# A change to a kernel

A Trainium2 kernel in raw Bass. Each change is traced through the code before it is run; then its result is given, and at the end why.

## The inputs

From the reference program:

~~~python
D_MODEL = 2048
BATCH = 1
SEQ = 256
DEPTH = 2
HEAD_DIM = 128
ATTN_WIDTH = D_MODEL // 2
N_HEADS_A = ATTN_WIDTH // HEAD_DIM
IDX_HEADS = 16
IDX_DIM = 64
INDEX_TOPK = 256
Q_BLOCK = 128
REL_BUCKETS = 32
REL_MAX_DIST = 128
CONV_CH = D_MODEL // 2
CONV_WIDTH = 31
POOL_WINDOWS = (2, 4, 8, 16)
POOL_GROUPS = len(POOL_WINDOWS)
POOL_CH = D_MODEL // POOL_GROUPS
N_GROUPS = 4
EXPERTS_PER_GROUP = 4
N_EXPERTS = N_GROUPS * EXPERTS_PER_GROUP
EXPERT_FF = D_MODEL // 4
INNER_TOPK = 2
IN_SPLITS = (ATTN_WIDTH, HEAD_DIM, HEAD_DIM, IDX_HEADS * IDX_DIM, IDX_DIM, IDX_HEADS, 2 * CONV_CH)
IN_WIDTH = sum(IN_SPLITS)
MIX_WIDTH = ATTN_WIDTH + CONV_CH
N_EVEN = (DEPTH + 1) // 2
N_ODD = DEPTH // 2
NORM_EPS = 1e-6
kernel_name = "dsa_conformer_pool_hmoe_hybrid"
_drawn_inputs = setup_inputs
def setup_inputs(seed: int = 0) -> dict:
    key = jax.random.key(seed)
    ks = jax.random.split(key, 24)
    def nrm(k, shape, scale):
        return jax.random.normal(k, shape, jnp.float32) * scale
    def gain(k, shape):
        return 1.0 + 0.05 * jax.random.normal(k, shape, jnp.float32)
    return {
        "x": nrm(ks[0], (BATCH, SEQ, D_MODEL), 1.0),
        "rel_bias": nrm(ks[1], (REL_BUCKETS, N_HEADS_A), 0.5),
        "mix_norm_e": gain(ks[2], (N_EVEN, D_MODEL)),
        "w_in_e": nrm(ks[3], (N_EVEN, D_MODEL, IN_WIDTH), D_MODEL ** -0.5),
        "q_norm_e": gain(ks[4], (N_EVEN, HEAD_DIM)),
        "k_norm_e": gain(ks[5], (N_EVEN, HEAD_DIM)),
        "conv_w_e": nrm(ks[6], (N_EVEN, CONV_WIDTH, CONV_CH), CONV_WIDTH ** -0.5),
        "conv_b_e": nrm(ks[7], (N_EVEN, CONV_CH), 0.02),
        "conv_ln_g_e": gain(ks[8], (N_EVEN, CONV_CH)),
        "conv_ln_b_e": nrm(ks[9], (N_EVEN, CONV_CH), 0.02),
        "w_out_e": nrm(ks[10], (N_EVEN, MIX_WIDTH, D_MODEL), MIX_WIDTH ** -0.5),
        "mix_norm_o": gain(ks[11], (N_ODD, D_MODEL)),
        "pool_w_o": nrm(ks[12], (N_ODD, POOL_GROUPS, POOL_CH, POOL_CH), POOL_CH ** -0.5),
        "pool_scale_o": gain(ks[13], (N_ODD, D_MODEL)),
        "ffn_norm": gain(ks[14], (DEPTH, D_MODEL)),
        "router_group_w": nrm(ks[15], (DEPTH, D_MODEL, N_GROUPS), D_MODEL ** -0.5),
        "router_group_b": nrm(ks[16], (DEPTH, N_GROUPS), 0.01),
        "router_expert_w": nrm(ks[17], (DEPTH, D_MODEL, N_EXPERTS), D_MODEL ** -0.5),
        "router_expert_b": nrm(ks[18], (DEPTH, N_EXPERTS), 0.01),
        "w_gate": nrm(ks[19], (DEPTH, N_EXPERTS, D_MODEL, EXPERT_FF), D_MODEL ** -0.5),
        "w_up": nrm(ks[20], (DEPTH, N_EXPERTS, D_MODEL, EXPERT_FF), D_MODEL ** -0.5),
        "w_down": nrm(ks[21], (DEPTH, N_EXPERTS, EXPERT_FF, D_MODEL), EXPERT_FF ** -0.5),
    }
def setup_inputs(seed=0):
    import zlib
    import numpy as np
    out = dict(_drawn_inputs(seed))
    spreads = {}
    factors = {'q_norm_e': 2.822,
     'k_norm_e': 2.755,
     'conv_ln_b_e': 3.107,
     'router_group_b': 3.613,
     'router_expert_b': 4.706}
    for name, (base, spread) in spreads.items():
        noise = np.random.default_rng([zlib.crc32(name.encode()), seed]).standard_normal(out[name].shape)
        drawn = base * np.exp(spread * noise) if base else spread * noise
        out[name] = __import__('jax').numpy.asarray(drawn.astype(out[name].dtype))
    for name, factor in factors.items():
        out[name] = (out[name] * factor).astype(out[name].dtype)
    return out
~~~

## The kernel

This version passes the check below. Parts that the changes do not touch are left out, as marked.

~~~python
from contextlib import ExitStack
import numpy as np
import concourse.bass as bass
from concourse import mybir
ALU = mybir.AluOpType
ACT = mybir.ActivationFunctionType
F32 = mybir.dt.float32
I32 = mybir.dt.int32
F32R = mybir.dt.float32r
X = mybir.AxisListType.X
P = 128
D = 2048
SEQ = 256
NT = SEQ // P
KC = D // P
HEADS, HD = 8, 128
# ... lines 17 to 19 left out
TAPS, CCH = 31, 1024
CC = CCH // P
PAD = TAPS - 1
# ... lines 23 to 30 left out
Q0 = 0
K0 = 1024
IQ0 = 1280
IK0 = 2304
GA0 = 2384
GG0 = 3408
# ... lines 37 to 49 left out
NPASS = 2 * NG + 1
V_CB, V_LG, V_LB, V_QN, V_KN = 0, CC, 2 * CC, 3 * CC, 3 * CC + 1
V_ROWS = 3 * CC + 2
CW_ROWS = TAPS * CC
CW_HALF = CW_ROWS // 2
# ... lines 55 to 73 stand in the diff
def job_number(name):
    return sum(n not in STREAM_END and n not in DIRECT for n, _ in JOBS[:JOB_AT[name] + 1])
def owner_before(name, bank):
    before = [n for n, banks in JOBS[:JOB_AT[name]] if bank in banks]
    return before[-1] if before else None
# ... lines 79 to 83 left out
def build(nc, a):
    x_in, out = a["x"], a["out"]
    ctx = ExitStack()
    with ctx:
# ... lines 88 to 106 left out
        rstd = sb("rstd", [P, 4, NT])
# ... lines 108 to 110 left out
        before = const_sb[:, P:2 * P]
# ... lines 112 to 119 left out
        def cut(at, *shape):
            n = int(np.prod(shape))
            assert at + n <= WORK, (at, n)
            flat = work[:, at:at + n]
            if len(shape) == 2:
                flat = flat.rearrange("p (a b) -> p a b", b=shape[1])
            if len(shape) == 3:
                flat = flat.rearrange("p (a b c) -> p a b c", b=shape[1], c=shape[2])
            return flat, at + n
        STAGES = 3
        GAIN_AT = CC * (PAD + SEQ) + CC * SEQ
        gain, _ = cut(GAIN_AT, D)
        uT, o = cut(0, CC, PAD + SEQ)
        conv, o = cut(o, CC, SEQ)
# ... lines 134 to 145 left out
        hsq, o = cut(o, NT, HEADS)
        hms, o = cut(o, NT, HEADS)
        hrs, o = cut(o, NT, HEADS)
        smax, o = cut(o, NT, HEADS)
        ssum, o = cut(o, NT, HEADS)
        srec, o = cut(o, NT, HEADS)
# ... lines 152 to 158 stand in the diff
        rstd_conv = top8[:, 0, NT:2 * NT]
        rstd_diag = il_relu[:, 1, 0:SEQ].rearrange("p (t s) -> p t s", t=NT)
        vsq = iqT
        qn = xn[:, 0:NT * HEADS * HD].rearrange("p (t c) -> p t c", t=NT)
        qT = iqT
        pT0 = qn.rearrange("p t c -> p (t c)")[:, 0:HEADS * P]
# ... lines 165 to 169 left out
        attnT = xn[:, NT * HEADS * HD:].rearrange("p (h s) -> p h s", h=HEADS)
# ... lines 171 to 205 left out
        vec_rows = conv.rearrange("p a b -> p (a b)")[:, 0:3 * P].rearrange("p (a b) -> p a b", a=3)
        one_hot = conv.rearrange("p a b -> p (a b)")[0:BUCKETS, 512:1024]
        rel_sb = conv.rearrange("p a b -> p (a b)")[0:BUCKETS, 1024:1024 + HEADS]
        bias_row = conv.rearrange("p a b -> p (a b)")[0:HEADS, 1536:2048]
        npass_i = sb("npass_i", [P, 4], I32)
        window_i = sb("window_i", [P, 2 * NPASS], I32)
        ps = ctx.enter_context(nc.psum_tensor("ps", [P, 8, 512], F32))
        bias_dram = nc.dram_tensor("bias_dram", [HEADS, 512], F32, kind="Internal").ap()
        CHUNK_PAIRS = ((0, 1), (2, 3), (4, 5), (6, 7))
        CONV_TAPS = CC * TAPS
# ... lines 216 to 239 left out
        conv_step = sem("conv_step")
# ... lines 241 to 247 left out
        score_step = sem("score_step")
# ... lines 249 to 253 left out
        logit_step = sem("logit_step")
        exp_done = sem("exp_done")
        prob_step = sem("prob_step")
        prob_done = sem("prob_done")
# ... lines 258 to 260 left out
        ln_step = sem("ln_step")
# ... lines 262 to 283 left out
        squared = sem("squared")
# ... lines 285 to 296 left out
        def in_block(kq, col, n):
            return lambda slot: [(ring[:, slot, 0:4 * n].rearrange("p (k n) -> p k n", k=4),
                                  w_in[:, 4 * kq:4 * kq + 4, col:col + n])]
        def kvi_block(kq):
            def parts(slot):
                out = []
                for h in range(2):
                    rows = slice(4 * kq + 2 * h, 4 * kq + 2 * h + 2)
                    both = ring[:, slot, h * HALF:h * HALF + 2 * (KVW + IKW)].rearrange("p (k n) -> p k n", k=2)
                    out.append((both[:, :, 0:KVW], w_in[:, rows, K0:K0 + KVW]))
                    out.append((both[:, :, KVW:KVW + IKW], w_in[:, rows, IK0:IK0 + IKW]))
                return out
            return parts
        def out_block(cq, n):
# ... lines 311 to 317 stand in the diff
            mixer_blocks += [out_block(half + q, n) for n in range(4) for q in range(2)]
        NMIX = len(mixer_blocks)
        MOE0 = [NMIX, NMIX + ROUND + NG]
        POOL0 = NMIX + ROUND
# ... lines 322 to 350 left out
        heads_before = [0]
        for i in range(12):
            heads_before.append(heads_before[-1] + len(indexer_heads(i)[1]))
        def emptied(name):
            kind, i = name.rstrip("0123456789"), int(name[-1] if name[-1].isdigit() else 0)
            if name in ("il10", "il11"):
# ... lines 357 to 363 stand in the diff
            for cols, name in ((slice(0, NG), "group"), (slice(NG, 20), "expert")):
                eng.dma_start(router_w[:, :, cols], a[f"router_{name}_w"][l].rearrange("(p k) g -> p k g", k=KC)) \
                    .then_inc(router_in, 16)
                eng.dma_start(router_b[:, cols], a[f"router_{name}_b"][l:l + 1, :].partition_broadcast(P)) \
# ... lines 368 to 370 left out
        def _(sp):
# ... lines 372 to 374 left out
            def small_loads():
# ... lines 376 to 378 left out
                for at, src, n in ((V_CB, row("conv_b_e", CC), CC), (V_LG, row("conv_ln_g_e", CC), CC),
                                   (V_LB, row("conv_ln_b_e", CC), CC), (V_QN, a["q_norm_e"], 1),
                                   (V_KN, a["k_norm_e"], 1)):
                    sp.dma_start(vec_rows[at:at + n, 0, :], src).then_inc(rows_in, 16)
# ... lines 383 to 386 left out
            for b, parts in enumerate(mixer_blocks):
# ... lines 388 to 392 left out
                for dst, src in parts(s):
                    sp.dma_start(dst, src).then_inc(mixer_in[s], 16)
# ... lines 395 to 444 left out
        def _(pool):
            def root(i):
# ... lines 447 to 450 left out
                nc.gpsimd.tensor_tensor(rstd[:, i], meansq[:, i], minus_half[:, 0:NT], ALU.pow) \
                    .then_inc(rstd_done, 1)
            def head_root(n, dst, tmp, src, width):
                nc.gpsimd.tensor_scalar(tmp, src, 1.0 / HD, EPS, ALU.mult, ALU.add).then_inc(head_ms, 1)
# ... lines 455 to 465 left out
            pool.wait_ge(ln_step, 4)
# ... lines 467 to 471 left out
        def _(act):
            def copy(out, in_, scale=1.0):
                return nc.scalar.activation(out, in_, ACT.Copy, scale=scale)
# ... lines 475 to 484 left out
            def wait_job(name):
                wait_for_job(act, name)
            at = [0]
            def split_to(end):
                for u in range(at[0], end):
# ... lines 490 to 494 left out
                    copy(split_hi[:, u % SPLITS, 0:n], raw_half(b % RING, u % 2, n)).then_inc(mixer_hi, 1)
                at[0] = end
            def split_past(name, more):
                split_to(STREAM_END[name] + more)
            for q in range(8):
                t, kq = q // 4, q % 4
                act.wait_ge(xT_done, q + 1)
                copy(hT[0][:, 4 * kq:4 * kq + 4, t * P:(t + 1) * P],
# ... lines 503 to 512 stand in the diff
            copy(vec_sb[:, 0:V_LG], ps[:, 2, 0:V_LG])
            copy(vec_sb[:, V_LG:V_QN], ps[:, 2, V_LG:V_QN], 0.5)
            copy(vec_sb[:, V_QN:V_ROWS], ps[:, 2, V_QN:V_ROWS])
            copy(cw_sb[:], ps[:, 2, 64:64 + CW_ROWS], 0.5).then_inc(vec_out, 1)
            act.wait_ge(vec_done, 2)
            copy(bias_row, ps[0:HEADS, 3, :]).then_inc(vec_out, 1)
            act.wait_ge(vec_out, 2)
            act.dma_start(bias_dram, bias_row).then_inc(bias_stored, 16)
            split_past("a0", 4)
            act.wait_ge(bias_stored, 16)
            act.dma_start(bias_up, bass.AP(tensor=bias_dram.tensor, offset=0,
                                           ap=[[1, P], [512, HEADS], [1, SEQ]])).then_inc(bias_loaded, 16)
            split_past("g0", 3)
            gate_tanh(0)
            def flipped_out(i):
                wait_job(f"flip{i}")
                copy(bias_sb[:, 4 * i:4 * i + 4, :].rearrange("p h s -> p (h s)"),
                     ps[:, 2:4, :].rearrange("p b n -> p (b n)")).then_inc(bias_out, 1)
            split_past("g0", 6)
            flipped_out(0)
            split_past("kvi", 2)
            flipped_out(1)
            split_past("kvi", 3)
            wait_job("kvi")
            copy(v_sb, ps[:, 6:8, P:2 * P])
            for h in range(2):
                copy(ik2[:, :, h * ID:(h + 1) * ID], ps[:, 6:8, KVW:KVW + ID])
            copy(iw_sb, ps[:, 6:8, KVW + ID:KVW + IKW], IH ** -0.5 * ID ** -0.5).then_inc(kvi_out, 1)
# ... lines 541 to 544 left out
            split_past("kvi", 7)
            wait_job("kT")
            copy(kT, ps[:, 0, 0:SEQ], vec_sb[:, V_KN:V_KN + 1])
            copy(ikT, ps[:, 0, SEQ:2 * SEQ]).then_inc(kT_out, 1)
            def iq_copy(i):
                wait_job(f"iq{i}")
                first = BANKS[f"iq{i}"][0]
                copy(iqT[:, 4 * i:4 * i + 4, :].rearrange("p c s -> p (c s)"),
                     ps[:, first:first + 2, :].rearrange("p b n -> p (b n)")).then_inc(iq_out, 1)
            split_past("iq0", 2)
            iq_copy(0)
# ... lines 556 to 568 stand in the diff
                    nc.scalar.activation(qn[:, t, 512 * i:512 * i + 512], ps[:, BANKS[f"q{i}"][t], :], ACT.Square).then_inc(qsq_done, 1)
            def q_out(i):
                t, hq = i // 2, i % 2
                wait_job(f"qT{i}")
                copy(qT[:, 4 * hq:4 * hq + 4, t * P:(t + 1) * P],
                     ps[:, BANKS[f"qT{i}"][0], :].rearrange("p (h s) -> p h s", h=4),
# ... lines 575 to 595 stand in the diff
                copy(dst, ps[:, BANKS[f"pT{i}"][0], :]).then_inc(pT_out, 1)
            for i in range(4):
                t, hq = i // 2, i % 2
                wait_job(f"oT{i}")
                copy(attnT[:, 4 * hq:4 * hq + 4, t * P:(t + 1) * P],
                     ps[:, BANKS[f"oT{i}"][0], :].rearrange("p (h s) -> p h s", h=4)).then_inc(oT_out, 1)
            for h in range(2):
# ... lines 603 to 609 stand in the diff
            for j in range(4):
                act.wait_ge(ln_step, 5 + j)
                for c in (2 * j, 2 * j + 1):
                    last = nc.scalar.activation(conv[:, c, :], conv[:, c, :], ACT.Identity,
                                                scale=vec_sb[:, V_LG + c:V_LG + c + 1], bias=vec_sb[:, V_LB + c:V_LB + c + 1])
                last.then_inc(gained, 1)
                act.wait_ge(gained, j + 1)
                nc.scalar.activation(th_conv[:, 2 * j:2 * j + 2, :], conv[:, 2 * j:2 * j + 2, :], ACT.Tanh) \
# ... lines 618 to 622 left out
            split_to(STREAM_END["wc3"])
            def moe_act(l):
# ... lines 625 to 631 left out
                for q in range(0, 8, 2):
                    t, kq = q // 4, q % 4
                    act.wait_ge(xT_done, 8 * (1 + l) + q + 1)
                    copy(hT32[:, 4 * kq:4 * kq + 4, t * P:(t + 1) * P], ps[:, q, :].rearrange("p (k s) -> p k s", k=4)) \
                        .then_inc(xT_out, 1)
                def split(p, first, last):
                    for u in range(first, last):
# ... lines 639 to 642 left out
                        copy(split_hi[:, u % SPLITS, :], raw_half(moe_slot(l, u // 2), u % 2)).then_inc(m["hi"], 1)
# ... lines 644 to 648 left out
                def slots_hi(p, q, w):
                    if q == 0:
                        unit_done(act, l, p - 1, EPG - 1, "u")
                    copy(hgT[0][:, 4 * q:4 * q + 4, :], sorted_x[:, 4 * q:4 * q + 4, bass.ds(w, P)]).then_inc(m["slots_hi"], 1)
                for i in range(8):
# ... lines 654 to 656 left out
                    copy(sorted_x[:, two, :], both).then_inc(m["sorted_out"], 1)
                    copy(hgT[0][:, two, :], both[:, :, 0:P]).then_inc(m["slots_hi"], 1)
# ... lines 659 to 663 left out
                def y_hi():
                    for b in range(4):
                        copy(y[0][:, b * 512:(b + 1) * 512], ps[:, BANK_Y + b, :]).then_inc(m["y_hi"], 1)
                def one_pass(p, first_pass=False):
                    w = act.value_load(window_i[0:1, bass.ds(p + (l * NPASS + 1), 1)], min_val=0, max_val=P)
                    def turned(e):
                        act.wait_ge(m["actT_done"], p * EPG + (e + 1))
                        copy(actT[e % 2][0], ps[:, BANK_T, :].rearrange("p (k s) -> p k s", k=FC)).then_inc(m["actT_hi"], 1)
# ... lines 672 to 684 left out
                    copy(comb_slot, ps[:, BANK_T, NT * P:NT * P + EPG]).then_inc(m["misc_out"], 1)
# ... lines 686 to 717 left out
            for u in range(2 * NG):
                if u == SPLITS:
                    for i in range(8):
                        act.wait_ge(dT_done, i + 1)
                        copy(dT[0][:, 2 * i:2 * i + 2, :], ps[:, i, :].rearrange("p (c s) -> p c s", c=2)).then_inc(pooled_hi, 1)
# ... lines 723 to 726 left out
                copy(split_hi[:, u % SPLITS, :], raw_half((POOL0 + u // 2) % RING, u % 2)).then_inc(pool_hi, 1)
            moe_act(1)
        @block.vector
        def _(dve):
            tt = nc.vector.tensor_tensor
            ts = nc.vector.tensor_scalar
            stt = nc.vector.scalar_tensor_tensor
# ... lines 734 to 739 left out
            def norm(i, permuted):
# ... lines 741 to 747 left out
                for n in range(4):
                    t, h = (n // 2, n % 2) if permuted else (n % 2, n // 2)
                    dst, src, by = xn[:, t * D:(t + 1) * D], x_sb[:, t, :], next_gain if i == 3 else gain
                    if permuted:
                        half = slice(8 * h, 8 * h + 8)
                        dst = sorted_x[:, half, t * P:(t + 1) * P]
                        src, by = [z.rearrange("p (j k) -> p k j", k=KC)[:, half, :] for z in (src, by)]
                    else:
                        half = slice(h * D // 2, (h + 1) * D // 2)
                        dst, src, by = dst[:, half], src[:, half], by[:, half]
                    stt(out=dst, in0=src, scalar=rstd[:, i, t:t + 1], in1=by, op0=ALU.mult, op1=ALU.mult).then_inc(xn_done, 1)
            def low(dst, full, hi):
                return tt(dst, full, hi.bitcast(F32), ALU.subtract)
# ... lines 761 to 772 left out
            def wait_job(name):
                wait_for_job(dve, name)
# ... lines 775 to 779 left out
            def convolve(more):
                end = min(at[1] + more, taps_open[0])
                for n in range(at[1], end):
                    c, w = conv_ops[n]
                    tap = cw_sb[:, w * CC + c:w * CC + c + 1]
                    if w == 0:
                        ts(conv[:, c, :], uT[:, c, 0:SEQ], tap, vec_sb[:, V_CB + c:V_CB + c + 1], ALU.mult, ALU.add) \
                            .then_inc(conv_step, 1)
                    else:
                        dve.wait_ge(conv_step, n - 1)
                        stt(out=conv[:, c, :], in0=uT[:, c, w:w + SEQ], scalar=tap, in1=conv[:, c, :],
                            op0=ALU.mult, op1=ALU.add).then_inc(conv_step, 1)
                at[1] = end
            def split_to(end, taps=0):
                for u in range(at[0], end):
# ... lines 795 to 798 left out
                    convolve(taps)
                at[0] = end
            def split_past(name, more, taps=0):
                split_to(STREAM_END[name] + more, taps)
            def gated_input(i):
# ... lines 804 to 810 stand in the diff
                taps_open[0] += CONV_TAPS // 2
            def normalise_q(i):
                for t in range(NT):
                    dve.wait_ge(qsq_done, NT * i + t + 1)
                    nc.vector.tensor_reduce(hsq[:, t, 4 * i:4 * i + 4],
                                            qn[:, t, 512 * i:512 * i + 512].rearrange("p (h d) -> p h d", h=4),
                                            X, ALU.add).then_inc(hsq_done, 1)
                convolve(2)
                for t in range(NT):
                    dve.wait_ge(head_rs, 2 + NT * i + t)
                    r = hrs[:, t, 4 * i:4 * i + 4].unsqueeze(2).to_broadcast([P, 4, HD])
                    tt(qn[:, t, 512 * i:512 * i + 512].rearrange("p (h d) -> p h d", h=4),
                       ps[:, BANKS[f"q{i}"][t], :].rearrange("p (h d) -> p h d", h=4), r, ALU.mult).then_inc(qn_done, 1)
            nc.vector.memset(uT[:, :, 0:PAD], 0.0)
            split_past("g0", 3)
            dve.wait_ge(vec_out, 1)
            gated_input(0)
            split_past("kvi", 3, 2)
            wait_job("kvi")
            dve.wait_ge(kvi_out, 2)
            dve.wait_ge(head_rs, 1)
            for t in range(NT):
                ts(k_sb[:, t, :], ps[:, 6 + t, 0:P], ksq[:, 4 + t:5 + t], None, ALU.mult).then_inc(k_scaled, 1)
            split_past("iq1", 3, 3)
# ... lines 835 to 841 stand in the diff
                for m, h in enumerate(heads):
                    start = n in (0, IH)
                    if not start:
                        dve.wait_ge(score_step, n)
                    last = stt(out=score[:, t, 0:S], in0=il_relu[:, i % 2, m * S:(m + 1) * S], scalar=iw_sb[:, t, h:h + 1],
                               in1=causal[:, SEQ - S:SEQ] if start else score[:, t, 0:S], op0=ALU.mult, op1=ALU.add)
                    last.then_inc(score_step, 1)
                    n += 1
# ... lines 850 to 858 stand in the diff
                    if r:
                        dve.wait_ge(topk_step, n - 2)
                    nc.vector.max(top8[:, t, :], src[:, t, 0:S]).then_inc(topk_step, 1)
                    n += 1
# ... lines 863 to 905 stand in the diff
            def add_job(name):
# ... lines 907 to 923 stand in the diff
            for t in range(NT):
                ts(rstd_diag[:, t, :], ident, rstd_conv[:, t:t + 1], None, ALU.mult).then_inc(diag_done, 1)
            add_job("wa3")
            def scale_conv(j):
                if j == 0:
                    wait_job("rstd")
                two = conv[:, 2 * j:2 * j + 2, :]
                tt(two, two, ps[:, BANKS["rstd"][0], 0:SEQ].unsqueeze(1).to_broadcast([P, 2, SEQ]), ALU.mult).then_inc(ln_step, 1)
            def silu(j):
                dve.wait_ge(th_conv_done, j + 1)
                two = conv[:, 2 * j:2 * j + 2, :]
                stt(out=two, in0=th_conv[:, 2 * j:2 * j + 2, :], scalar=1.0, in1=two, op0=ALU.add, op1=ALU.mult) \
                    .then_inc(conv_done, 1)
            def lo_of_conv(j):
                dve.wait_ge(conv_hi, j + 1)
                two = slice(2 * j, 2 * j + 2)
                low(convT[1][:, two, :], conv[:, two, :], convT[0][:, two, :]).then_inc(conv_lo, 1)
# ... lines 941 to 952 left out
            for n in range(4):
                split_past(f"wc{n}", min(2, 4 * (3 - n)))
                if n == 0:
                    dve.wait_ge(x_added, 8)
                add_job(f"wc{n}")
            def moe_dve(l):
# ... lines 959 to 963 left out
                def split(p, first, last):
                    for u in range(first, last):
# ... lines 966 to 969 left out
                steps = [0]
                def chain(ins):
                    steps[0] += 1
                    ins.then_inc(m["route_step"], 1)
                    dve.wait_ge(m["route_step"], steps[0])
                def first_max(dst, src, val):
                    chain(nc.vector.tensor_reduce(val, src, X, ALU.max))
# ... lines 977 to 980 left out
                col = lambda i: stat[:, i, :].unsqueeze(2)
                dve.wait_ge(m["router_done"], 1)
                dve.wait_ge(router_in, 16 * 4 * (l + 1))
                src = ps[:, 2, 0:64].rearrange("p (t c) -> p t c", t=NT)[:, :, 0:20]
# ... lines 985 to 1056 left out
                def add_y(p, i):
# ... lines 1058 to 1060 left out
                    tt(cols, ps[:, BANK_Y + b, :], cols, ALU.add).then_inc(m["x_moved"], 1)
# ... lines 1062 to 1065 left out
                def one_pass(p, first_pass=False):
                    w = dve.value_load(window_i[0:1, bass.ds(p + (l * NPASS + 1), 1)], min_val=0, max_val=P)
                    def gate(e):
                        dve.wait_ge(m["th_gate_done"], p * EPG + (e + 1))
                        stt(out=gated[:, e % 2, :], in0=th_gate[:, e % 2, :], scalar=1.0, in1=ps[:, e % 2, :],
                            op0=ALU.add, op1=ALU.mult).then_inc(m["gated_done"], 1)
# ... lines 1072 to 1147 left out
            for i in range(8):
# ... lines 1149 to 1154 left out
                tt(mixed[:, i % 2, :], ps[:, i, :], scale_bc[:, g * 512:(g + 1) * 512], ALU.mult).then_inc(mix_step, 1)
                dve.wait_ge(mix_step, 2 * i + 1)
                cols = x_sb[:, t, g * 512:(g + 1) * 512]
                tt(cols, mixed[:, i % 2, :], cols, ALU.add).then_inc(mix_step, 1)
            moe_dve(1)
        @block.tensor
        def _(pe):
            mm = nc.tensor.matmul
# ... lines 1163 to 1166 left out
            def turn_vectors():
# ... lines 1168 to 1172 left out
                mm(ps[0:HEADS, 3, :], rel_sb, one_hot, start=True, stop=True).then_inc(vec_done, 1)
# ... lines 1174 to 1182 left out
            def start_job(name):
                for b in BANKS[name]:
                    if (owner := owner_before(name, b)) is not None:
                        signal, count = emptied(owner)
                        pe.wait_ge(signal, count)
# ... lines 1188 to 1203 left out
            def channels_job(name, between=lambda q: None):
                start_job(name)
                for q in range(8):
                    between(q)
                    w = next_unit(2, 512)
                    for k in range(2):
                        first, end = q == 0 and k == 0, q == 7 and k == 1
# ... lines 1211 to 1215 left out
            def tokens_job(name, between=lambda q: None):
                start_job(name)
                for q in range(8):
                    between(q)
                    w = next_unit(2, 512)
                    for k in range(2):
                        for t, b in enumerate(BANKS[name]):
                            last = product(ps[:, b, :], pick_parts(hT, ALL, 2 * q + k, slice(t * P, (t + 1) * P)),
                                           pick_parts(w, ALL, k), q == 0 and k == 0, q == 7 and k == 1)
                    last.then_inc(mixer_used, 1)
# ... lines 1226 to 1235 left out
            def out_job(name, parts, between=lambda q: None):
                start_job(name)
                for q in range(4):
                    between(q)
                    w = next_unit(2, 512)
                    for k in range(2):
                        for t, b in enumerate(BANKS[name]):
# ... lines 1243 to 1245 left out
            def direct_job(name, src, between=lambda q: None):
                start_job(name)
                for q in range(4):
                    between(q)
                    b = DIRECT0 + 2 * int(name[-1]) + q // 2
                    if q % 2 == 0:
                        pe.wait_ge(mixer_in[b % RING], mixer_landed(b))
                    w = raw_half(b % RING, q % 2).rearrange("p (k n) -> p k n", k=2)
                    for k in range(2):
                        for t, bank in enumerate(BANKS[name]):
                            last = mm(ps[:, bank, :], src[:, 2 * q + k, t * P:(t + 1) * P], w[:, k, :],
                                      start=q == 0 and k == 0, stop=q == 3 and k == 1)
                    if q % 2:
                        last.then_inc(direct_used, 1)
# ... lines 1260 to 1267 left out
            def flip_bias(i):
# ... lines 1269 to 1271 left out
                for c in range(2):
                    heads = slice(4 * i + 2 * c, 4 * i + 2 * c + 2)
                    last = mm(ps[:, 2 + c, :], upside, bias_up[:, heads, :].rearrange("p h s -> p (h s)"), start=True, stop=True)
                last.then_inc(job_done, 1)
            def indexer(i):
                start_job(f"il{i}")
                t, heads = indexer_heads(i)
                S = (t + 1) * P
                for m, h in enumerate(heads):
                    rows = slice((h % 2) * ID, (h % 2 + 1) * ID)
                    last = mm(ps[:, BANKS[f"il{i}"][0], m * S:(m + 1) * S], iqT[rows, h // 2, t * P:(t + 1) * P],
                              ikT[rows, 0:S], start=True, stop=True)
                last.then_inc(job_done, 1)
            def turn_q(i):
                start_job(f"qT{i}")
                t, hq = i // 2, i % 2
                pe.wait_ge(qn_done, 2 * hq + t + 1)
# ... lines 1289 to 1301 stand in the diff
                start_job(f"pT{i}")
                t, st, hq = (0, 0, i) if i < 2 else (1, (i - 2) // 2, i % 2)
                pe.wait_ge(prob_done, t + 1)
                lg = (logits0, bias_sb)[t]
                for h in range(4):
                    last = turn(ps[:, BANKS[f"pT{i}"][0], h * P:(h + 1) * P], lg[:, 4 * hq + h, st * P:(st + 1) * P])
                last.then_inc(job_done, 1)
            def attend(i):
                start_job(f"oT{i}")
                t, hq = i // 2, i % 2
                pe.wait_ge(pT_out, 2 + 4 * t)
                for st in range(t + 1):
                    probs = pT1[:, st, hq * 512:(hq + 1) * 512] if t else pT0[:, hq * 512:(hq + 1) * 512]
                    last = mm(ps[:, BANKS[f"oT{i}"][0], :], v_sb[:, st, :], probs, start=(st == 0), stop=(st == t))
                last.then_inc(job_done, 1)
            def channel_sum(name, src, h):
                if h == 0:
                    start_job(name)
                for c in range(4 * h, 4 * h + 4):
                    last = mm(ps[:, BANKS[name][0], 0:SEQ], ones[:], src[:, c, :], start=(c == 0), stop=(c == CC - 1))
                if h:
                    last.then_inc(job_done, 1)
            def squares_sum(h):
                if h == 0:
                    start_job("var")
                for t in range(NT):
                    for c in range(4 * h, 4 * h + 4):
                        last = mm(ps[:, BANKS["var"][0], t:t + 1], vsq[:, c, t * P:(t + 1) * P], ones[:, 0:1],
                                  start=(c == 0 and t == 0), stop=(c == CC - 1), skip_group_check=True)
                if h:
                    last.then_inc(job_done, 1)
            def beside_a0(q):
                if q == 5:
                    turn_vectors()
            def beside_kvi(q):
                if q in (2, 5):
                    flip_bias(q // 3)
# ... lines 1339 to 1384 stand in the diff
                last = mm(ps[:, BANKS["rstd"][0], t * P:(t + 1) * P], ones[:], rstd_diag[:, t, :], start=True, stop=True)
            last.then_inc(job_done, 1)
            out_job("wc0", convT, lambda q: pe.wait_ge(conv_lo, q + 1))
            for n in range(1, 4):
                out_job(f"wc{n}", convT)
            def moe_pe(l):
# ... lines 1391 to 1394 left out
                for t in range(NT):
                    for k in range(KC):
                        last = mm(ps[:, 2, 32 * t:32 * t + 20], hT32[:, k, t * P:(t + 1) * P], router_w[:, k, :],
# ... lines 1398 to 1400 left out
                for t in range(NT):
                    cols = slice(8 * t, 8 * t + NG)
                    mm(ps[:, BANK_T, cols], before, oneh[:, t, :], start=True, stop=False)
                    if t:
                        mm(ps[:, BANK_T, cols], ones[:], oneh[:, 0, :], start=False, stop=False)
                    mm(ps[:, BANK_T, cols], ones[:], lower[:, 0, :], start=False, stop=False)
                    mm(ps[:, BANK_T, cols], ones[:], lower[:, 1, :], start=False, stop=True)
                for at, what in ((16, oneh), (24, lower)):
                    mm(ps[:, BANK_T, at:at + NG], ones[:], what[:, 0, :], start=True, stop=False)
                    mm(ps[:, BANK_T, at:at + NG], ones[:], what[:, 1, :], start=False, stop=True)
                mm(ps[:, BANK_T, 32:32 + NG], before, oneh[:, 0, :], start=True, stop=True)
                mm(ps[:, BANK_T, 40:40 + NG], before, oneh[:, 1, :], start=True, stop=False)
                mm(ps[:, BANK_T, 40:40 + NG], ones[:], oneh[:, 0, :], start=False, stop=True).then_inc(m["rank_done"], 1)
                pe.wait_ge(m["pick_ready"], 1)
                for i in range(8):
                    if i >= 6:
                        pe.wait_ge(m["slots_hi"], i - 3)
                    for k in (2 * i, 2 * i + 1):
                        for t in range(NT):
                            last = mm(ps[:, GATHER_BANK[i], (k % 2) * SEQ:(k % 2 + 1) * SEQ],
# ... lines 1421 to 1423 left out
                def scatter(p, i):
# ... lines 1425 to 1429 left out
                    for part in range(2):
                        last = mm(ps[:, BANK_Y + b, :], pickT[:, t, :], y[part][:, b * 512:(b + 1) * 512],
# ... lines 1432 to 1522 left out
    before = (i[:, None] < i[None, :]).astype(np.float32)
# ... lines 1524 to 1553 left out
~~~

## The check

Each version is built for the chip and then run in the instruction-level simulator with its race detector on. The run must end, and the outputs must be finite and agree with the reference within bounds. A version can fail by a data race, a semaphore race, a deadlock, NaN or inf, wrong values, a read of memory that it has not written, or a refusal by the build. The simulator fills memory that was never written with NaN and refuses most reads of bytes that still belong to an earlier tile.

## Change 1, to the kernel above

~~~diff
--- before.py
+++ after.py
@@ -55,19 +55,20 @@
 def mixer0_jobs():
     jobs = [("a0", (0, 1)), ("g0", (4, 5)), ("flip0", (2, 3)), ("flip1", (2, 3)), ("kvi", (6, 7)), ("iq0", (4, 5)), ("kT", (0,)),
             ("iq1", (2, 3))]
+    jobs += [("q0", (0, 1))]
     jobs += [(f"il{i}", (6 + i % 2,)) for i in range(12)]
-    jobs += [("a1", (0, 1)), ("g1", (4, 5)), ("q0", (2, 3)), ("q1", (0, 1))]
-    jobs += [(f"qT{i}", ((6, 7, 4, 5)[i],)) for i in range(4)]
-    jobs += [("lg0", (2, 3)), ("lg1", (4, 5, 6, 7))]
-    jobs += [(f"pT{i}", ((0, 1, 2, 3, 0, 1)[i],)) for i in range(6)]
-    jobs += [(f"oT{i}", (4 + i,)) for i in range(4)]
-    jobs += [("wa0", (2, 3)), ("wa1", (0, 1)), ("wa2", (4, 5)), ("wa3", (6, 7)), ("mean", (2,)), ("var", (3,)), ("rstd", (2,))]
-    jobs += [("wc0", (0, 1)), ("wc1", (4, 5)), ("wc2", (6, 7)), ("wc3", (0, 1))]
+    jobs += [("q1", (4, 5)), ("a1", (2, 3))]
+    jobs += [(f"qT{i}", ((0, 1, 4, 5)[i],)) for i in range(4)]
+    jobs += [("lg0", (0, 1)), ("g1", (6, 7)), ("lg1", (4, 5)), ("lg2", (0, 1))]
+    jobs += [(f"pT{i}", ((4, 5, 0, 1, 4, 5)[i],)) for i in range(6)]
+    jobs += [(f"oT{i}", ((0, 1, 4, 5)[i],)) for i in range(4)]
+    jobs += [("wa0", (2, 3)), ("wa1", (6, 7)), ("mean", (2,)), ("wa2", (0, 1)), ("wa3", (4, 5)), ("var", (3,)), ("rstd", (2,))]
+    jobs += [("wc0", (6, 7)), ("wc1", (0, 1)), ("wc2", (4, 5)), ("wc3", (6, 7))]
     return jobs
 JOBS = mixer0_jobs()
 JOB_AT = {name: i for i, (name, _) in enumerate(JOBS)}
 BANKS = dict(JOBS)
-STREAM = [(name, 8) for name in ("a0", "g0", "kvi", "iq0", "iq1", "a1", "g1", "q0", "q1")]
+STREAM = [(name, 8) for name in ("a0", "g0", "kvi", "iq0", "iq1", "q0", "q1", "a1", "g1")]
 STREAM += [(f"wc{n}", 4) for n in range(4)]
 DIRECT = [f"wa{n}" for n in range(4)]
 STREAM_END = {name: sum(k for _, k in STREAM[:i + 1]) for i, (name, _) in enumerate(STREAM)}
@@ -152,7 +153,7 @@
         bias_sb = xn[:, NT * HEADS * HD:].rearrange("p (h s) -> p h s", h=HEADS)
         logits0 = il_relu.rearrange("p a b -> p (a b)").rearrange("p (h s) -> p h s", h=HEADS)
         bias_up = iqT
-        th_glu = logits0.rearrange("p h s -> p (h s)").rearrange("p (c s) -> p c s", s=SEQ)
+        th_glu = [logits0.rearrange("p h s -> p (h s)").rearrange("p (c s) -> p c s", s=SEQ), conv[:, 4:8, :]]
         th_conv = uT.rearrange("p a b -> p (a b)")[:, 0:CC * SEQ].rearrange("p (h s) -> p h s", h=CC)
         mean_sb = il_relu[:, 0, 0:SEQ]
         rvar = top8[:, 0, 0:NT]
@@ -311,7 +312,7 @@
             return lambda slot: [(ring[:, slot, :].rearrange("p (k n) -> p k n", k=4),
                                   w_out[:, 4 * cq:4 * cq + 4, n * 512:n * 512 + 512])]
         mixer_blocks = []
-        for col in (GA0, GG0, K0, IQ0, IQ0 + 512, GA0 + 512, GG0 + 512, Q0, Q0 + 512):
+        for col in (GA0, GG0, K0, IQ0, IQ0 + 512, Q0, Q0 + 512, GA0 + 512, GG0 + 512):
             mixer_blocks += [kvi_block(kq) if col == K0 else in_block(kq, col, 512) for kq in range(4)]
         DIRECT0 = len(mixer_blocks)
         for half in (0, 2):
@@ -357,7 +358,7 @@
                 i = int(name[2:])
             return {"a": (u_done, i + 1), "g": (th_done, i + 1), "flip": (bias_out, i + 1), "kvi": (k_scaled, 2), "iq": (iq_out, i + 1),
                     "kT": (kT_out, 1), "il": (relu_done, i + 1), "q": (qn_done, 2 * i + 2), "qT": (qT_out, i + 1),
-                    "lg": (logit_step, 3 + 3 * i), "mean": (ln_step, 1), "var": (ln_step, 4), "rstd": (ln_step, 8),
+                    "lg": (logit_step, min(3 + 3 * i, 7)), "mean": (ln_step, 1), "var": (ln_step, 4), "rstd": (ln_step, 8),
                     "wa": (x_added, 2 * i + 2), "wc": (x_added, 2 * i + 10), "pT": (pT_out, i + 1),
                     "oT": (oT_out, i + 1)}[kind]
         def load_router(eng, l):
@@ -503,10 +504,8 @@
                      ps[:, q, :].rearrange("p (k s) -> p k s", k=4)).then_inc(normed_hi, 1)
             def gate_tanh(i):
                 wait_job(f"g{i}")
-                if i:
-                    act.wait_ge(score_step, heads_before[12])
                 first = BANKS[f"g{i}"][0]
-                nc.scalar.activation(th_glu, ps[:, first:first + 2, :].rearrange("p b (c s) -> p (b c) s", s=SEQ),
+                nc.scalar.activation(th_glu[i], ps[:, first:first + 2, :].rearrange("p b (c s) -> p (b c) s", s=SEQ),
                                      ACT.Tanh, scale=0.5).then_inc(th_done, 1)
             split_to(7)
             act.wait_ge(vec_done, 1)
@@ -556,13 +555,11 @@
             split_past("iq1", 2)
             iq_copy(1)
             for i in range(12):
-                split_past("iq1", 4 + i)
+                split_past("iq1", 3 + i // 2)
                 wait_job(f"il{i}")
                 if i >= 2:
                     act.wait_ge(score_step, heads_before[i - 1])
                 nc.scalar.activation(il_relu[:, i % 2, :], ps[:, BANKS[f"il{i}"][0], :], ACT.Relu).then_inc(relu_done, 1)
-            split_past("g1", 3)
-            gate_tanh(1)
             def q_squares(i):
                 wait_job(f"q{i}")
                 for t in range(NT):
@@ -575,21 +572,25 @@
                      vec_sb[:, V_QN:V_QN + 1]).then_inc(qT_out, 1)
             split_past("q0", 2)
             q_squares(0)
-            split_past("q1", 0)
+            split_past("q1", 2)
             q_squares(1)
-            for i in range(4):
-                q_out(i)
+            split_past("q1", 6)
+            q_out(0)
+            q_out(1)
+            split_past("q1", 7)
+            q_out(2)
+            q_out(3)
             for t, lg in enumerate((logits0, bias_sb)):
-                act.wait_ge(logit_step, 5 + 3 * t)
                 for h in range(HEADS):
+                    if h % 4 == 0:
+                        split_past("a1", 2 + 2 * t + h // 4)
+                    if h == 0:
+                        act.wait_ge(logit_step, (5, 9)[t])
                     last = nc.scalar.activation(lg[:, h, :], lg[:, h, :], ACT.Exp, bias=smax[:, t, h:h + 1],
                                                 accum_out=ssum[:, t, h:h + 1])
                 last.then_inc(exp_done, 1)
-            for t, lg in enumerate((logits0, bias_sb)):
-                act.wait_ge(prob_step, t + 1)
-                for h in range(HEADS):
-                    last = copy(lg[:, h, :], lg[:, h, :], srec[:, t, h:h + 1])
-                last.then_inc(prob_done, 1)
+            split_past("g1", 0)
+            gate_tanh(1)
             for i in range(6):
                 wait_job(f"pT{i}")
                 dst = pT0[:, i * 512:(i + 1) * 512] if i < 2 else pT1[:, (i - 2) // 2, (i % 2) * 512:(i % 2) * 512 + 512]
@@ -603,7 +604,7 @@
                 act.wait_ge(ln_step, 2 + h)
                 half = slice(4 * h, 4 * h + 4)
                 nc.scalar.activation(vsq[:, half, :], conv[:, half, :], ACT.Square).then_inc(squared, 1)
-            split_past("q1", 4)
+            split_past("g1", 4)
             def hi_of_conv(j):
                 act.wait_ge(conv_done, j + 1)
                 copy(convT[0][:, 2 * j:2 * j + 2, :], conv[:, 2 * j:2 * j + 2, :]).then_inc(conv_hi, 1)
@@ -804,7 +805,7 @@
                 wait_job(f"a{i}")
                 dve.wait_ge(th_done, i + 1)
                 first = BANKS[f"a{i}"][0]
-                stt(out=uT[:, 4 * i:4 * i + 4, PAD:PAD + SEQ], in0=th_glu, scalar=1.0,
+                stt(out=uT[:, 4 * i:4 * i + 4, PAD:PAD + SEQ], in0=th_glu[i], scalar=1.0,
                     in1=ps[:, first:first + 2, :].rearrange("p b (c s) -> p (b c) s", s=SEQ),
                     op0=ALU.add, op1=ALU.mult).then_inc(u_done, 1)
                 dve.wait_ge(u_done, i + 1)
@@ -835,7 +836,9 @@
             dve.wait_ge(ident_in, 16)
             n = 0
             for i in range(12):
-                split_past("iq1", 4 + i)
+                split_past("iq1", 3 + i // 2)
+                if i and i % 2 == 0:
+                    convolve(3)
                 t, heads = indexer_heads(i)
                 S = (t + 1) * P
                 dve.wait_ge(relu_done, i + 1)
@@ -850,9 +853,7 @@
             dve.wait_ge(score_step, n)
             n = 0
             for r in range(TOPK // 8):
-                split_past("g1", r)
-                if r == 4:
-                    gated_input(1)
+                split_past("q0", r)
                 for t in range(NT):
                     S = (t + 1) * P
                     src = picked if r else score
@@ -863,43 +864,60 @@
                     dve.wait_ge(topk_step, n)
                     nc.vector.match_replace(picked[:, t, 0:S], top8[:, t, :], src[:, t, 0:S], TAKEN).then_inc(topk_step, 1)
                     n += 1
-            split_past("q0", 0)
+            normalise_q(0)
+            split_past("q1", 0)
             dve.wait_ge(topk_step, n)
             for t in range(NT):
                 S = (t + 1) * P
                 ts(picked[:, t, 0:S], picked[:, t, 0:S], TAKEN, -NEG, ALU.is_equal, ALU.mult).then_inc(topk_step, 1)
+            split_past("q1", 2)
+            normalise_q(1)
+            split_past("q1", 3)
             dve.wait_ge(topk_step, n + 2)
             for t in range(NT):
                 S = (t + 1) * P
                 stt(out=picked[:, t, 0:S], in0=picked[:, t, 0:S], scalar=NEG, in1=causal[:, SEQ - S:SEQ],
                     op0=ALU.add, op1=ALU.add).then_inc(topk_step, 1)
-            split_past("q0", 1)
+            split_past("q1", 5)
             dve.wait_ge(topk_step, n + 4)
             dve.wait_ge(bias_out, 2)
             for t, (dst, src) in enumerate(((logits0, bias_sb[:, :, P:SEQ]), (bias_sb, bias_sb))):
                 S = (t + 1) * P
                 tt(dst, src, picked[:, t, 0:S].unsqueeze(1).to_broadcast([P, HEADS, S]), ALU.add).then_inc(logit_step, 1)
                 dve.wait_ge(logit_step, t + 1)
-            split_past("q0", 3)
-            normalise_q(0)
-            split_past("q1", 0, 3)
-            normalise_q(1)
+                split_past("q1", 6 + t)
+            split_past("a1", 0, 1)
             flat0 = logits0.rearrange("p h s -> p (h s)")
             flat1 = bias_sb.rearrange("p h s -> p (h s)")
-            for t, (flat, lg) in enumerate(((flat0, logits0), (flat1, bias_sb))):
-                wait_job(f"lg{t}")
-                first, end = BANKS[f"lg{t}"][0], BANKS[f"lg{t}"][-1] + 1
-                src = ps[:, first:end, :].rearrange("p b n -> p (b n)")
+            def add_logits(i, flat):
+                wait_job(f"lg{i}")
+                first = BANKS[f"lg{i}"][0]
+                src = ps[:, first:first + 2, :].rearrange("p b n -> p (b n)")
                 stt(out=flat, in0=src, scalar=HD ** -0.5, in1=flat, op0=ALU.mult, op1=ALU.add).then_inc(logit_step, 1)
-                dve.wait_ge(logit_step, 3 + 3 * t)
+            def row_max(t, lg, steps):
+                dve.wait_ge(logit_step, steps)
                 nc.vector.tensor_reduce(hms[:, t, :], lg, X, ALU.max).then_inc(logit_step, 1)
-                dve.wait_ge(logit_step, 4 + 3 * t)
+                dve.wait_ge(logit_step, steps + 1)
                 ts(smax[:, t, :], hms[:, t, :], -1.0, None, ALU.mult).then_inc(logit_step, 1)
-            for t in range(NT):
-                convolve(8)
+            add_logits(0, flat0)
+            row_max(0, logits0, 3)
+            split_past("a1", 1)
+            add_logits(1, flat1[:, 0:1024])
+            split_past("a1", 2)
+            add_logits(2, flat1[:, 1024:2048])
+            row_max(1, bias_sb, 7)
+            split_past("a1", 4, 1)
+            def normalise_probs(t, lg):
                 dve.wait_ge(exp_done, t + 1)
                 nc.vector.reciprocal(srec[:, t, :], ssum[:, t, :]).then_inc(prob_step, 1)
-            convolve(20)
+                dve.wait_ge(prob_step, t + 1)
+                tt(lg, lg, srec[:, t, :].unsqueeze(2).to_broadcast([P, HEADS, (t + 1) * P]), ALU.mult).then_inc(prob_done, 1)
+            normalise_probs(0, logits0)
+            split_past("g1", 0, 2)
+            normalise_probs(1, bias_sb)
+            convolve(3)
+            gated_input(1)
+            convolve(26)
             def add_x(n, t, bank):
                 cols = x_sb[:, t, n * 512:(n + 1) * 512]
                 tt(cols, ps[:, bank, :], cols, ALU.add).then_inc(x_added, 1)
@@ -907,17 +925,19 @@
                 wait_job(name)
                 for t, bank in enumerate(BANKS[name]):
                     add_x(int(name[-1]), t, bank)
-            for n in range(3):
-                convolve(36)
+            for n in range(2):
+                convolve(31)
                 add_job(f"wa{n}")
+            split_past("g1", 2)
             convolve(CONV_TAPS)
+            add_job("wa2")
             wait_job("mean")
             ts(mean_sb, ps[:, BANKS["mean"][0], 0:SEQ], 1.0 / CCH, None, ALU.mult).then_inc(ln_step, 1)
             dve.wait_ge(ln_step, 1)
             for h in range(2):
                 half = conv[:, 4 * h:4 * h + 4, :]
                 tt(half, half, mean_sb.unsqueeze(1).to_broadcast([P, 4, SEQ]), ALU.subtract).then_inc(ln_step, 1)
-            split_past("q1", 4)
+            split_past("g1", 4)
             wait_job("var")
             ts(rvar, ps[:, BANKS["var"][0], 0:NT], 1.0 / CCH, EPS, ALU.mult, ALU.add).then_inc(ln_step, 1)
             dve.wait_ge(ln_pool, 1)
@@ -1289,13 +1309,15 @@
                 for h in range(4):
                     last = turn(ps[:, BANKS[f"qT{i}"][0], h * P:(h + 1) * P], qn[:, t, (4 * hq + h) * HD:(4 * hq + h + 1) * HD])
                 last.then_inc(job_done, 1)
-            def logits(t):
-                start_job(f"lg{t}")
+            def logits(i):
+                start_job(f"lg{i}")
+                t, first = (0, 0) if i == 0 else (1, 4 * (i - 1))
                 S = (t + 1) * P
                 per = 512 // S
                 pe.wait_ge(qT_out, 2 * t + 2)
-                for h in range(HEADS):
-                    last = mm(ps[:, BANKS[f"lg{t}"][h // per], (h % per) * S:(h % per + 1) * S],
+                for m in range(2 * per):
+                    h = first + m
+                    last = mm(ps[:, BANKS[f"lg{i}"][m // per], (m % per) * S:(m % per + 1) * S],
                               qT[:, h, t * P:(t + 1) * P], kT[:, 0:S], start=True, stop=True)
                 last.then_inc(job_done, 1)
             def turn_probs(i):
@@ -1339,46 +1361,53 @@
             def beside_iq0(q):
                 if q == 4:
                     turn_k()
-            def beside_a1(q):
-                if q == 2:
+            def beside_q0(q):
+                if q == 1:
                     pe.wait_ge(iq_out, 2)
                     pe.wait_ge(kT_out, 1)
-                if q >= 2:
-                    indexer(q - 2)
+                if 1 <= q <= 6:
+                    indexer(2 * q - 2)
+                    indexer(2 * q - 1)
+            def beside_a1(q):
+                if q in (4, 5):
+                    turn_q(2 * q - 8)
+                    turn_q(2 * q - 7)
+                if q == 7:
+                    logits(0)
             def beside_g1(q):
-                if q < 6:
-                    indexer(6 + q)
-            def beside_wa3(q):
-                if q == 2:
+                if q < 2:
+                    logits(1 + q)
+            def beside_wa2(q):
+                if q == 0:
                     pe.wait_ge(conv_step, CONV_TAPS // 2)
                     channel_sum("mean", conv, 0)
+            def beside_wa3(q):
+                if q == 0:
+                    pe.wait_ge(conv_step, CONV_TAPS)
+                    channel_sum("mean", conv, 1)
+                if q == 3:
+                    for h in range(2):
+                        pe.wait_ge(squared, h + 1)
+                        squares_sum(h)
             turn_x(0, 0)
             channels_job("a0", beside_a0)
             channels_job("g0")
             kvi_job(beside_kvi)
             channels_job("iq0", beside_iq0)
             channels_job("iq1")
+            tokens_job("q0", beside_q0)
+            tokens_job("q1")
             channels_job("a1", beside_a1)
             channels_job("g1", beside_g1)
-            tokens_job("q0")
-            tokens_job("q1")
-            for i in range(4):
-                turn_q(i)
-            for t in range(NT):
-                logits(t)
             for i in range(6):
                 turn_probs(i)
             for i in range(4):
                 attend(i)
             pe.wait_ge(oT_out, 4)
-            for n in range(3):
-                direct_job(f"wa{n}", attnT)
+            direct_job("wa0", attnT)
+            direct_job("wa1", attnT)
+            direct_job("wa2", attnT, beside_wa2)
             direct_job("wa3", attnT, beside_wa3)
-            pe.wait_ge(conv_step, CONV_TAPS)
-            channel_sum("mean", conv, 1)
-            for h in range(2):
-                pe.wait_ge(squared, h + 1)
-                squares_sum(h)
             start_job("rstd")
             pe.wait_ge(diag_done, NT)
             for t in range(NT):
~~~

### Trace

1. Hunks in order.
- Jobs: q0 moves ahead of il*, q1 ahead of a1/g1; lg1 splits into lg1/lg2; most later banks change; STREAM becomes ..., iq1, q0, q1, a1, g1, wc0...
- th_glu becomes a pair; the second is conv[:, 4:8, :].
- mixer_blocks columns are reordered.
- emptied("lg") becomes min(3 + 3i, 7).
- ACT: gate_tanh loses its score_step wait, split points move, the probability copies go, and gate_tanh(1) follows the exps. The last pre-norm split becomes split_past("g1", 4).
- DVE: new split points, normalise_q earlier, add_logits/row_max, normalise_probs, gated_input(1) late, a new split_past("g1", 2) before the mean.
- PE: logits(i), the beside_* functions, mean and var sums inside wa2/wa3.

2. Does the block order match the stream? Columns are GA0, GG0, K0, IQ0, IQ0+512, Q0, Q0+512, GA0+512, GG0+512, four blocks each. Names are a0, g0, kvi, iq0, iq1, q0, q1, a1, g1, eight units each. They agree: STREAM_END is 40 for iq1, 48 for q0, 56 for q1, 64 for a1, 72 for g1.

3. Does job_done numbering hold? The non-stream order in JOBS is flip0, flip1, kT, il0-11, qT0-3, lg0-2, pT0-5, oT0-3, mean, var, rstd. PE runs il in q0 (q=1..6), qT in a1 (q=4,5), lg0 at a1 q=7, lg1/lg2 at g1 q=0,1, then pT, oT. The mean increments at wa3 q=0, var at wa3 q=3, then rstd. Same order.

4. Do logit_step counts fit? Mask adds give 1, 2; add_logits(0) gives 3; row_max(0) 4, 5; add_logits(1) 6; add_logits(2) 7; row_max(1) 8, 9. emptied returns 3, 6, 7 for lg0, lg1, lg2, and ACT waits (5, 9). Shapes: lg0 has per=4, so 8 heads in two banks; lg1 has per=2, first=0, so heads 0-3; lg2 has heads 4-7. flat1 halves of 1024 match.

5. Bank owners. qT0/qT1 take banks 0, 1 from q0 (qn_done 2). qT2/qT3 take 4, 5 from q1 (qn_done 4). lg0 waits qT_out 1, 2; lg1 waits qT_out 3, 4; lg2 waits logit_step 3. g1 takes 6, 7 from il10/il11. wa0 takes 2, 3 from a1 (u_done 2), wa1 takes 6, 7 from g1 (th_done 2). mean's bank 2 belongs to wa0 (x_added 2). rstd waits ln_step 1. wc0..wc3 wait x_added 4, 6, 8, 10. Every reused bank has a wait on its reader.

6. Could il_relu be overwritten while th_glu[0] is still read? start_job("q0") takes bank 1 from a0 and waits u_done 1; il0 follows on PE, and ACT waits for il0. Ordered. For th_glu[1] in conv[:, 4:8]: the second half of the taps opens only in gated_input(1), after `dve.wait_ge(u_done, i + 1)`. The earlier bias_row there was stored before `act.wait_ge(bias_stored, 16)`. Ordered, taking conv_ops (left out) as running the first half first.

7. normalise_probs: reciprocal waits exp_done t+1, and the multiply waits prob_step t+1. That wait is needed, since the Trainium skill page "VectorE: DVE Perf Modes" says the drain does not make a same-engine read after write safe. turn_probs waits prob_done t+1. Complete.

8. Does the split hand-over advance through q1, a1 and g1? During topk DVE reaches q1's units. ACT supplies hi for q1[0..1] before q_squares(0), the rest in split_past("q1", 2). q_squares(0) needs only q0, whose eight lo units DVE finished at i=10 (3 + 5 = 8). For a1 q=4, qn_done 3 needs normalise_q(1); DVE reaches it after a1[0..1], which ACT splits before q_squares(1). ACT then splits up to a1[5], does q_out(0) and q_out(1), then a1[6], q_out(2) and q_out(3). The exps split g1[0..4] while DVE splits g1[0], g1[1], then g1[2..3]. DVE's g1[4..7] need ACT's split_past("g1", 0), which follows the exps. This part advances.

9. After g1, who splits units 72 and 73 (wc0[0], wc0[1])? On DVE the order is:
`for n in range(2): convolve(31); add_job(f"wa{n}")`, `split_past("g1", 2)`, `convolve(CONV_TAPS)`, `add_job("wa2")`, `wait_job("mean")`, then the `ln_step` increments.
DVE's count stands at 72 after `split_past("g1", 0, 2)`, so this call really handles units 72 and 73. The lo part is `full - hi` by `low(dst, full, hi)`, so it consumes split_hi, written by ACT's `copy(split_hi[...]).then_inc(mixer_hi, 1)`. The wait itself is in left-out lines 795 to 798; a correct lo part cannot be formed without it.

10. When does ACT produce hi for 72 and 73? After the exps: `split_past("g1", 0)` leaves its count at 72, then gate_tanh(1), six pT copies, four oT copies, and
`for h in range(2): act.wait_ge(ln_step, 2 + h)` with the squares, and only then `split_past("g1", 4)`. No split call lies between. So mixer_hi stays at 72 until ln_step reaches 3.

11. Can ln_step reach 2 meanwhile? Its first increment is `ts(mean_sb, ...)`, behind split_past("g1", 2) on DVE's in-order queue. The second and third are the mean subtractions, later still. Pool waits `ln_step, 4`, and ACT's other waits concern 5 and up. No other engine is printed as raising ln_step. So DVE waits for mixer_hi 73, ACT waits for ln_step 2, and DVE alone can give that. The cycle does not depend on timing or on SPLITS.

12. Did the previous version have this order? It had DVE's `split_past("q1", 4)` after the three ln_step increments, q1 being the last stream then, and no split beyond it before. ACT's square loop matched that order. The new DVE call moved two units in front of the mean, while ACT's call stayed behind the squares.

13. PE meanwhile goes on to wa2 q=0, where `pe.wait_ge(conv_step, CONV_TAPS // 2)` asks for 124 taps, or to wa3 q=0 asking for 248. Those taps sit behind the stuck split on DVE, so PE stops too.

14. Weighing: bank ownership, job numbers, logit counts and the new aliases close. The remaining place is a circular wait certain on every schedule: DVE's lo split of wc0's first units before ln_step, ACT's hi split after ln_step. If the hidden split had no wait for hi, it would be a race instead, which the preceding version makes unlikely. The forecast is a deadlock soon after wa1.

Verdict before the run: it deadlocks (chance of passing: 4 in 100).

### Result

The version deadlocked.

~~~text
DeadlockException: Deadlock detected!
simulate(): machine quiescent with 61 timeline(s) still parked — deadlock:
  core 0 I-173: parked on SemWait { wait: SyncWait { sync_type: semaphore, id: 173, ant_name: Some("direct_used"), wait_mode: sem_ge_imm, wait_value: Some(7), wait_reg: None }, receive_overhead_ns: 0 }
  core 0 I-1873: parked on SemWait { wait: SyncWait { sync_type: semaphore, id: 146, ant_name: Some("ln_step"), wait_mode: sem_ge_imm, wait_value: Some(4), wait_reg: None }, receive_overhead_ns: 35 }
  core 0 I-2218: parked on SemWait { wait: SyncWait { sync_type: semaphore, id: 146, ant_name: Some("ln_step"), wait_mode: sem_ge_imm, wait_value: Some(2), wait_reg: None }, receive_overhead_ns: 8 }
[cut]
~~~

## Trying a fix

Steps 9 to 11 found it. I-2218 parks on `ln_step` 2, the square loop's wait; I-1873 on `ln_step` 4, Pool's. The message is cut before any `mixer_hi` line. ACT must supply units 72 and 73 after the oT copies, before the squares, keeping DVE's early split.

~~~diff
--- before.py
+++ after.py
@@ -601,4 +601,5 @@
                 copy(attnT[:, 4 * hq:4 * hq + 4, t * P:(t + 1) * P],
                      ps[:, BANKS[f"oT{i}"][0], :].rearrange("p (h s) -> p h s", h=4)).then_inc(oT_out, 1)
+            split_past("g1", 2)
             for h in range(2):
                 act.wait_ge(ln_step, 2 + h)
~~~

ACT now raises mixer_hi for units 72 and 73 before it waits for ln_step, so DVE can finish its taps and the mean. By then PE has consumed all g1 units, and oT_out 4 lets the direct jobs free ring slots. The later split_past("g1", 4) adds only units 74 and 75. The risk is a hidden fault after the mean, in the new var sum or a left-out alias; it looks smaller than the chance of passing. Chance of passing: 85 in 100.

The patched version passed the check.

The run confirms that the added ACT split ends the deadlock, and the check found no second fault behind it; the patched version was not run on a chip. The patch cures the fault and keeps the whole change, DVE's early split included. It adds no wait of its own beyond those inside the split, whose lines are left out. Taking units 72 and 73 out of DVE's `split_past("g1", 2)` instead would also break the cycle, giving up the early split.

## Why change 1 failed

The deciding rule comes from the code: each engine's program waits in order, so a wait must not stand in front of the very increment on which its own fulfilment depends. Before the change both engines split wc0's first units after DVE's three `ln_step` increments, with `split_past("q1", 4)` on each side.

A chip would hang too (not run); the Trainium skill page "Debugging Trainium Hangs" names unsatisfiable semaphore waits as a cause.

The trace in hindsight. The forecast was right, and steps 9 to 11 decided it.

Step 13 is false in "Those taps sit behind the stuck split on DVE" as applied to 124. By the printed calls 123 taps are issued after `convolve(26)` and 185 after two `convolve(31)`, so wa2's wait is met. Only wa3's 248 blocks, which `direct_used` waiting for 7 fits: PE has then finished wa0 to wa2 and given 6.

Step 8 is false in "DVE's g1[4..7] need ACT's split_past("g1", 0)". The exp loop already brings ACT's count to 69, so only g1[5..7] need it.

Step 9 inferred the hi wait from left-out lines. The deadlock, and the pass of the patched version once ACT splits those units earlier, bear it out. Step 6 took the order of `conv_ops` on trust.

To carry over. When a split shared by two in-order engines is moved earlier on one of them, compare both engines' running unit counts at that place. Check that the producer's matching split does not stand behind a wait that only the consumer's later instructions can satisfy.
